# A change to a kernel

A Trainium2 kernel in Tile. Each change is traced through the code before it is run; then its result is given, and at the end why.

## The inputs

From the reference program:

~~~python
D_MODEL = 1024
BATCH = 1
SEQ = 512
DEPTH = 1
CONV_WIDTH = 512
CONV_K = 31
HGRN_HEADS = 4
HGRN_DK = 128
HGRN_DV = 128
HGRN_KW = HGRN_HEADS * HGRN_DK
HGRN_VW = HGRN_HEADS * HGRN_DV
CHUNK = 64
MEM_LEN = 256
XA_HEADS = 4
XA_HEAD_DIM = D_MODEL // XA_HEADS
N_GROUPS = 4
EXPERTS_PER_GROUP = 8
N_EXPERTS = N_GROUPS * EXPERTS_PER_GROUP
TOP_K = 2
D_FF = 512
EPS = 1e-6
ROUTER_BIAS_SCALE = 0.01
_COLS = (CONV_WIDTH, CONV_WIDTH, HGRN_KW, HGRN_KW, HGRN_VW, HGRN_VW, D_MODEL, D_MODEL)
IN_COLS = sum(_COLS)
SPLITS = [sum(_COLS[:i]) for i in range(1, len(_COLS))]
kernel_name = 'hybrid_conv_hgrn2_xattn_hmoe_layer'
_drawn_inputs = setup_inputs
def setup_inputs(seed: int = 0) -> dict:
    key = jax.random.key(seed)
    ks = iter(jax.random.split(key, 32))
    def nrm(shape, fan_in):
        return jax.random.normal(next(ks), shape, jnp.float32) * (fan_in ** -0.5)
    def gain(shape):
        return 1.0 + 0.02 * jax.random.normal(next(ks), shape, jnp.float32)
    def small(shape, scale):
        return scale * jax.random.normal(next(ks), shape, jnp.float32)
    L = DEPTH
    return {
        'x': jax.random.normal(next(ks), (BATCH, SEQ, D_MODEL), jnp.float32),
        'mem': jax.random.normal(next(ks), (BATCH, MEM_LEN, D_MODEL), jnp.float32),
        'norm_mix_g': gain((L, D_MODEL)),
        'w_in': nrm((L, D_MODEL, IN_COLS), D_MODEL),
        'conv_w': nrm((L, CONV_K, CONV_WIDTH), CONV_K),
        'conv_b': small((L, CONV_WIDTH), 0.02),
        'conv_ln_g': gain((L, CONV_WIDTH)),
        'conv_ln_b': small((L, CONV_WIDTH), 0.02),
        'conv_w_out': nrm((L, CONV_WIDTH, D_MODEL), CONV_WIDTH),
        'hgrn_lb_logits': small((L + 1, HGRN_KW), 0.5),
        'hgrn_onorm_g': gain((L, HGRN_DV)),
        'hgrn_w_out': nrm((L, HGRN_VW, D_MODEL), HGRN_VW),
        'w_mix_out': nrm((L, D_MODEL, D_MODEL), D_MODEL),
        'norm_xa_g': gain((L, D_MODEL)),
        'norm_mem_g': gain((L, D_MODEL)),
        'xa_w_q': nrm((L, D_MODEL, D_MODEL), D_MODEL),
        'xa_w_k': nrm((L, D_MODEL, D_MODEL), D_MODEL),
        'xa_w_v': nrm((L, D_MODEL, D_MODEL), D_MODEL),
        'xa_w_o': nrm((L, D_MODEL, D_MODEL), D_MODEL),
        'norm_ffn_g': gain((L, D_MODEL)),
        'router_group_w': nrm((L, D_MODEL, N_GROUPS), D_MODEL),
        'router_group_b': small((L, N_GROUPS), ROUTER_BIAS_SCALE),
        'router_expert_w': nrm((L, D_MODEL, N_EXPERTS), D_MODEL),
        'router_expert_b': small((L, N_EXPERTS), ROUTER_BIAS_SCALE),
        'moe_w_gate': nrm((L, N_EXPERTS, D_MODEL, D_FF), D_MODEL),
        'moe_w_up': nrm((L, N_EXPERTS, D_MODEL, D_FF), D_MODEL),
        'moe_w_down': nrm((L, N_EXPERTS, D_FF, D_MODEL), D_FF),
        'final_norm_g': gain((D_MODEL,)),
    }
def setup_inputs(seed=0):
    import zlib
    import numpy as np
    out = dict(_drawn_inputs(seed))
    spreads = {}
    factors = {'norm_mix_g': 3.029,
     'conv_b': 2.827,
     'conv_ln_g': 12.345,
     'conv_ln_b': 14.28,
     'hgrn_onorm_g': 5.244,
     'norm_xa_g': 8.0,
     'norm_mem_g': 4.897,
     'router_group_b': 44.264,
     'router_expert_b': 38.504,
     'final_norm_g': 9.73,
     'norm_ffn_g': 8.0}
    for name, (base, spread) in spreads.items():
        noise = np.random.default_rng([zlib.crc32(name.encode()), seed]).standard_normal(out[name].shape)
        drawn = base * np.exp(spread * noise) if base else spread * noise
        out[name] = jnp.asarray(drawn.astype(out[name].dtype))
    for name, factor in factors.items():
        out[name] = (out[name] * factor).astype(out[name].dtype)
    return out
~~~

## The kernel

This version passes the check below. Parts that the changes do not touch are left out, as marked.

~~~python
from contextlib import ExitStack
import numpy as np
import concourse.bacc as bacc
import concourse.bass as bass
import concourse.tile as tile
from concourse import bass_utils, mybir
from concourse._compat import with_exitstack
from concourse.bass import ds
F32 = mybir.dt.float32
F32R = mybir.dt.float32r
BF16 = mybir.dt.bfloat16
I32 = mybir.dt.int32
U8 = mybir.dt.uint8
AF = mybir.ActivationFunctionType
OP = mybir.AluOpType
# ... lines 16 to 18 left out
EPS = 1e-6
BIG = 1e30
T = 512
D = 1024
NB = 4
# ... lines 24 to 27 left out
NE = 32
FF = 512
LEVELS = (64, 32, 16, 8, 4, 2, 1)
NST = 4
# ... lines 32 to 46 left out
def free_size(ap):
    return int(np.prod(ap.shape[1:]))
# ... lines 49 to 54 left out
def pe_cost(out, kw):
    n = free_size(out)
    if kw.get("lhsT") is not None and kw["lhsT"].dtype == F32R:
        return 0.42 * n if n >= 256 else 213
    return 1.68 * n if kw.get("lhsT") is not None else 110
@with_exitstack
def tile_layer(ctx, tc, x, mem, norm_mix_g, w_in, conv_w, conv_b, conv_ln_g, conv_ln_b, conv_w_out,
# ... lines 62 to 68 left out
    V, S, G, PE = meters
# ... lines 70 to 73 left out
    w_in, conv_w, conv_w_out = w_in[0], conv_w[0], conv_w_out[0]
    hgrn_w_out, w_mix_out = hgrn_w_out[0], w_mix_out[0]
    xa_w_q, xa_w_k, xa_w_v, xa_w_o = xa_w_q[0], xa_w_k[0], xa_w_v[0], xa_w_o[0]
    moe_w_gate, moe_w_up, moe_w_down = moe_w_gate[0], moe_w_up[0], moe_w_down[0]
    const = ctx.enter_context(tc.tile_pool(name="const", bufs=1))
    keep = ctx.enter_context(tc.tile_pool(name="keep", bufs=1))
    pool = ctx.enter_context(tc.tile_pool(name="pool", bufs=3))
    psum = ctx.enter_context(tc.tile_pool(name="psum", bufs=8, space=PSUM))
    ctx.enter_context(tc.manual_schedule())
    def unit(name, dt=F32):
# ... lines 84 to 91 stand in the diff
    def plan_t(w, c0, ncols, nk):
        for c in range(c0, c0 + ncols, 256):
            for k in range(0, nk, 4):
                plan.append((w, k, 4, c, 256))
    def plan_n(w, c0, ncols):
        for c in range(c0, c0 + ncols, 512):
            for k in range(0, 8, 2):
                plan.append((w, k, 2, c, 512))
    raws, splits, used = [], [], [0]
    RAW, SPL, WIDE = 4, 3, 16
    extra = []
    def push_raw():
        i = len(raws)
        w, k, nk, c, n = plan[i]
        if i < WIDE:
            if i % 2 == 0:
                raws.append(unit("raw2"))
            else:
                raws.append(raws[i - 1])
# ... lines 111 to 116 left out
        raw = pool.tile([128, 1024], F32, name="raw", tag="raw", bufs=2)
        nc.sync.dma_start(out=raw.rearrange("p (k c) -> p k c", k=nk),
                          in_=w[k * 128:(k + nk) * 128, c:c + n].rearrange("(k p) c -> p k c", p=128))
        raws.append(raw)
    def push_split(lo_eng=None):
# ... lines 122 to 125 left out
        hi, lo = q4("wh", F32R, "wh"), q4("wl", F32R, "wl")
        raw = raws[i][:, i % 2 * 1024:][:, :1024] if i < WIDE else raws[i]
        S.copy(out=hi, in_=raw)
        (lo_eng or (V if i < WIDE and i % 2 else G)).tensor_tensor(out=lo, in0=raw, in1=hi.bitcast(F32), op=OP.subtract)
        splits.append(tuple(t.rearrange("p (k c) -> p k c", k=nk) for t in (hi, lo)))
# ... lines 131 to 154 left out
    def step(t):
        try:
            t[1] = next(t[0]) or 0
# ... lines 158 to 162 left out
        while threads if t is None else t in threads:
            step(t or threads[0])
    def start_thread(gen):
        t = [gen, 0]
        threads.append(t)
# ... lines 168 to 171 left out
    def mm3(ps, a, b, start, stop):
        if len(b[0].shape) == 3:
            ps = ps.rearrange("p (b t) -> p b t", t=128)
        PE.matmul(ps, lhsT=a[0], rhs=b[0], start=start, stop=False)
        PE.matmul(ps, lhsT=a[0], rhs=b[1], start=False, stop=False)
        PE.matmul(ps, lhsT=a[1], rhs=b[0], start=False, stop=stop)
    def gemm_t(ncols, nk, act, n, evac, parts=1, mid=None):
        for c in range(0, ncols, 256):
            pss = [bank("pt") for _ in range(2)]
            ws = []
            for kh in range(nk // 4):
                ws.append(chunk(SPL if parts == 1 else 2))
                for f in range(2):
                    if parts == 1:
                        for kk in range(4):
                            k = kh * 4 + kk
                            mm3(pss[f][:, :n], [t[:, kk, f * 128:(f + 1) * 128] for t in ws[kh]], act(k),
# ... lines 189 to 194 left out
            if parts > 1:
                m = n // parts
                for q in range(parts):
                    for f in range(2):
                        for k in range(nk):
                            mm3(pss[f][:, q * m:(q + 1) * m],
                                [t[:, k % 4, f * 128:(f + 1) * 128] for t in ws[k // 4]],
# ... lines 202 to 206 left out
    def gemm_n(act, blocks, evac, stagger=False, mid=None, after={}):
        pss = [bank("pn") for _ in range(blocks)]
# ... lines 209 to 213 left out
        for j in range(2 if stagger else 4):
            w = chunk()
            for b in range(blocks):
# ... lines 217 to 220 left out
            if j in after:
                after[j]()
        if stagger:
            ws = [chunk(2), chunk(2)]
            for b in range(blocks):
                for j in range(2):
                    part(2 + j, ws[j], b)
                    if j == 0 and b == blocks - 1:
# ... lines 229 to 232 left out
                if b == blocks - 1:
                    ahead(used[0])
    plan_t(xa_w_k, 0, D, 8)
    plan_n(xa_w_v, 0, D)
# ... lines 237 to 243 left out
    plan_t(w_in, 6 * 512, 2 * D, 8)
    plan_t(hgrn_w_out, 0, D, 4)
    plan_t(conv_w_out, 0, D, 4)
    plan_n(w_mix_out, 0, D)
    plan_t(xa_w_q, 0, D, 8)
    plan_n(xa_w_o, 0, D)
    xs = keep.tile([128, NB, D], F32, name="xs")
    memx = unit("memx").rearrange("p (b d) -> p b d", b=2)
    grow = q4("grow")
# ... lines 253 to 255 left out
    for _ in range(2):
        push_raw()
    gmix = q4("gmix")
    extra.append(lambda: nc.sync.dma_start(out=gmix, in_=norm_mix_g.to_broadcast([128, D])))
    for b in range(NB):
        extra.append(lambda b=b: nc.sync.dma_start(out=xs[:, b, :], in_=x[b * 128:(b + 1) * 128, :]))
# ... lines 262 to 274 left out
    ident = const.tile([128, 128], F32, name="ident")
    G.affine_select(ident, ones, pattern=[[1, 128]], compare_op=OP.is_equal, fill=0.0, base=0,
                    channel_multiplier=-1)
    identr = const.tile([128, 128], F32R, name="identr")
    V.tensor_copy(out=identr, in_=ident)
    onesr = const.tile([128, 128], F32R, name="onesr")
    V.tensor_copy(out=onesr, in_=ones)
    st = const.tile([128, 96], F32, name="st")
    def rsqrt_steps(v, y, t):
        V.tensor_scalar(y.bitcast(I32), v.bitcast(I32), 1, None, op0=OP.arith_shift_right)
        yield
        V.tensor_scalar(y.bitcast(I32), y.bitcast(I32), -1.0, float(0x5F3759DF), op0=OP.mult, op1=OP.add)
        yield
        for _ in range(3):
            V.scalar_tensor_tensor(t, y, -0.5, v, op0=OP.mult, op1=OP.mult)
            yield
            V.tensor_tensor(out=t, in0=t, in1=y, op=OP.mult)
            yield
            V.scalar_tensor_tensor(y, t, 1.5, y, op0=OP.add, op1=OP.mult)
            yield
    def rsqrt(ssq, y, t, n):
        V.tensor_scalar(ssq, ssq, 1.0 / n, EPS, op0=OP.mult, op1=OP.add)
        for _ in rsqrt_steps(ssq, y, t):
            pass
    def rsqrt_col(v, y, t, p):
        V.tensor_scalar(y.bitcast(I32), v.bitcast(I32), 1, None, op0=OP.arith_shift_right)
        yield
        V.tensor_scalar(y.bitcast(I32), y.bitcast(I32), -1.0, float(0x5F3759DF), op0=OP.mult, op1=OP.add)
        yield
        V.scalar_tensor_tensor(t, y, v, y, op0=OP.mult, op1=OP.mult)
        yield
        V.tensor_scalar(t, t, -0.5, 1.5, op0=OP.mult, op1=OP.add)
        yield
        V.tensor_tensor(out=y, in0=y, in1=t, op=OP.mult)
        yield
        V.scalar_tensor_tensor(t, y, v, y, op0=OP.mult, op1=OP.mult)
        yield
        V.tensor_scalar(p, t, 0.375, -1.25, op0=OP.mult, op1=OP.add)
        yield
        V.tensor_scalar(p, p, t, 1.875, op0=OP.mult, op1=OP.add)
        yield
        V.tensor_tensor(out=y, in0=y, in1=p, op=OP.mult)
        yield
# ... lines 318 to 325 left out
        ps = bank("px")
# ... lines 327 to 329 left out
        S.copy(out=dst_h, in_=pv)
        V.tensor_tensor(out=dst_l, in0=pv, in1=dst_h.bitcast(F32), op=OP.subtract)
# ... lines 332 to 335 left out
    V.tensor_copy(out=gmem, in_=pg[:, :8])
    sq = [q4("sq") for _ in range(2)]
# ... lines 338 to 354 left out
    vec_at, at, small = {}, 0, []
# ... lines 356 to 390 left out
    def prepare():
        yield from until("x")
        yield 20000
        for b in range(NB):
            sq = q4("sq")
# ... lines 396 to 398 left out
        for b in range(NB):
# ... lines 400 to 402 left out
            for k2 in range(2):
                sl = slice(b * 128, (b + 1) * 128)
# ... lines 405 to 409 left out
        V.tensor_copy(out=vecs, in_=pv[:, :32])
        V.tensor_scalar(taps, pv[:, 128:128 + TAPS * 4], 0.5, None, op0=OP.mult)
        lbe = tmp[:, 384:400]
        V.tensor_tensor(out=lbe[:, 8:12], in0=vec("lb0", 0, 4), in1=vec("lb1", 0, 4), op=OP.max)
        V.tensor_tensor(out=lbe[:, 0:4], in0=vec("lb0", 0, 4), in1=lbe[:, 8:12], op=OP.subtract)
        V.tensor_tensor(out=lbe[:, 4:8], in0=vec("lb1", 0, 4), in1=lbe[:, 8:12], op=OP.subtract)
        S.activation(lbe[:, 0:8], lbe[:, 0:8], AF.Exp)
        V.tensor_tensor(out=lbe[:, 12:16], in0=lbe[:, 0:4], in1=lbe[:, 4:8], op=OP.add)
# ... lines 418 to 425 left out
        G.iota(prow, pattern=[[1, 128]], base=0, channel_multiplier=0)
        G.iota(pcol, pattern=[[0, 128]], base=0, channel_multiplier=1)
        xr = tmp[:, 768:896].bitcast(I32)
        V.tensor_tensor(out=xr, in0=pcol, in1=prow, op=OP.bitwise_xor)
        V.tensor_tensor(out=trib, in0=prow, in1=pcol, op=OP.is_ge)
        caus, half = tmp[:, 896:1024], tmp[:, 1024:1152]
        V.tensor_tensor(out=caus, in0=prow, in1=pcol, op=OP.is_gt)
# ... lines 433 to 436 left out
        V.tensor_copy(out=masks[:, 7, :], in_=ident)
# ... lines 438 to 447 left out
        G.iota(it1, pattern=[[1, 128]], base=1, channel_multiplier=0, allow_small_or_imprecise_dtypes=True)
        G.iota(dn, pattern=[[-1, 4]], base=4, channel_multiplier=0, allow_small_or_imprecise_dtypes=True)
        V.tensor_scalar(dn, dn, BIG, None, op0=OP.mult)
        G.iota(e_row, pattern=[[1, 32]], base=0, channel_multiplier=0, allow_small_or_imprecise_dtypes=True)
        G.iota(e_col, pattern=[[0, 1]], base=0, channel_multiplier=1)
# ... lines 453 to 456 left out
        V.tensor_copy(out=kc[:, 0:1], in_=kc[:, 6:7].bitcast(I32))
        V.tensor_scalar(kc[:, 2:3], kc[:, 0:1], -1.0, 32.0, op0=OP.mult, op1=OP.add)
        V.tensor_scalar(kc[:, 3:4], kc[:, 0:1], -1e6, 1e6 * NST, op0=OP.mult, op1=OP.add)
        V.tensor_tensor(out=kc[:, 2:3], in0=kc[:, 2:3], in1=kc[:, 3:4], op=OP.max)
        V.memset(R2, 0.0)
        V.tensor_tensor(out=wr, in0=wr, in1=vec("ffn", 0, 8)[:, :, None].to_broadcast([128, 8, 36]), op=OP.mult)
# ... lines 463 to 475 left out
        V.tensor_tensor(out=keyT[:, i, :], in0=ps, in1=rmem, op=OP.mult)
# ... lines 477 to 502 left out
    def hgrn_state():
# ... lines 504 to 507 left out
        sq = q4("sq")
        for b in range(NB):
            po = bank("po")
            for h in range(NH):
                sl = slice(h * 128, (h + 1) * 128)
# ... lines 513 to 516 left out
            if b < NB - 1:
# ... lines 518 to 524 left out
                for h in range(NH):
                    sl = slice(h * 128, (h + 1) * 128)
# ... lines 527 to 535 left out
            for h in range(NH):
                S.activation(sq[:, :128], oN[:, b, h * 128:(h + 1) * 128], AF.Square,
                             accum_out=ssq[:, b * 4 + h:b * 4 + h + 1])
            yield now()
        rsqrt(ssq, y, t, 4 * 128)
        V.tensor_scalar(y, y, 0.5, None, op0=OP.mult)
# ... lines 542 to 552 left out
            V.scalar_tensor_tensor(gT[:, h, :], ps, vec("on", 0), gT[:, h, :], op0=OP.mult, op1=OP.mult)
# ... lines 554 to 611 left out
        V.tensor_tensor(out=kevb, in0=cvb[:, :, 127:128].to_broadcast([128, 16, 128]), in1=cvb, op=OP.subtract)
        S.activation(ke, ke, AF.Exp)
        yield from scores(6, prev, prev, at)
        V.tensor_copy(out=elast, in_=qe.rearrange("p c (n t) -> p (c n) t", t=128)[:, :, 127])
        V.tensor_tensor(out=qe, in0=qe, in1=qT, op=OP.mult)
        yield
        V.tensor_tensor(out=ke, in0=ke, in1=kT, op=OP.mult)
# ... lines 619 to 625 left out
        ps = bank(name)
# ... lines 627 to 630 left out
    def conv():
# ... lines 632 to 654 left out
        S.activation(mu, pmu, AF.Copy, scale=1.0 / CW)
        sq = u4("sq")
# ... lines 657 to 668 left out
        V.tensor_copy(out=v, in_=pvar)
        yield
        V.tensor_scalar(v, v, 1.0 / CW, EPS, op0=OP.mult, op1=OP.add)
        V.tensor_scalar(y.bitcast(I32), v.bitcast(I32), 1, None, op0=OP.arith_shift_right)
        V.tensor_scalar(y.bitcast(I32), y.bitcast(I32), -1.0, float(0x5F3759DF), op0=OP.mult, op1=OP.add)
        yield
        for _ in range(3):
# ... lines 676 to 679 left out
        for c in range(6):
            if c < 4:
                V.tensor_tensor(out=cv[:, c, :], in0=cv[:, c, :], in1=y, op=OP.mult)
                V.tensor_scalar(cv[:, c, :], cv[:, c, :], hv[:, c:c + 1], hv[:, 4 + c:5 + c], op0=OP.mult, op1=OP.add)
                S.activation(sq[:, c, :], cv[:, c, :], AF.Tanh)
            if 0 < c < 5:
                V.scalar_tensor_tensor(cv[:, c - 1, :], sq[:, c - 1, :], 1.0, cv[:, c - 1, :], op0=OP.add, op1=OP.mult)
# ... lines 687 to 692 left out
    for c in range(2):
        def ev_cg(i, ps):
            S.activation(uT[:, 2 * c + i, :], ps, AF.Tanh, scale=0.5)
# ... lines 696 to 706 left out
    def ev_gate(i, ps):
# ... lines 708 to 710 left out
        S.activation(gates[w][i // 4][:, i % 4, :], ps, AF.Tanh, scale=0.5)
    gemm_t(2 * D, 8, act_h, T, ev_gate)
# ... lines 713 to 715 left out
        V.scalar_tensor_tensor(t, t, 1.0, ps, op0=OP.add, op1=OP.mult)
    gemm_t(D, 4, lambda k: (ohl[0][:, k, :], ohl[1][:, k, :]), T, ev_rec)
    drain()
    mT = act_pair("m")
    def ev_conv(i, ps):
        t0, t1 = (gates[w][i // 4][:, i % 4, :] for w in range(2))
        V.scalar_tensor_tensor(t0, t0, 1.0, ps, op0=OP.add, op1=OP.mult)
        V.tensor_tensor(out=t0, in0=t0, in1=t1, op=OP.add)
        h, l = (mT[j][i // 4][:, i % 4, :] for j in range(2))
        S.copy(out=h, in_=t0)
        G.tensor_tensor(out=l, in0=t0, in1=h.bitcast(F32), op=OP.subtract)
    gemm_t(D, 4, lambda k: (chl[0][:, k, :], chl[1][:, k, :]), T, ev_conv)
    gxa = q4("gxa")
    nc.sync.dma_start(out=gxa, in_=norm_xa_g.to_broadcast([128, D]))
    h2T = [[unit("h2", F32R).rearrange("p (b k t) -> p b k t", b=4, k=4) for _ in range(2)] for _ in range(2)]
    def resid(b, c, ps, half, col):
        t = xs[:, b, c * 512:(c + 1) * 512]
        V.scalar_tensor_tensor(t, ps, half, t, op0=OP.mult, op1=OP.add)
        sq = q4("sq")
        S.activation(sq[:, :512], t, AF.Square, accum_out=st[:, col + 4 * c + b:col + 4 * c + b + 1])
    xg = [unit("xg").rearrange("p (b d) -> p b d", b=NB) for _ in range(2)]
# ... lines 737 to 741 left out
    def h2_first():
        for b in range(NB):
            gained(b, 0, G)
        yield now() + 5000
        for b in range(NB):
            h2_piece(b, 0)
            yield now()
    gemm_n(taker(mT), NB, lambda b, ps: resid(b, 0, ps, 0.5, 64))
# ... lines 750 to 756 left out
    def split_kv(h):
        t = unit("kv", F32R).rearrange("p (i two m) -> p i two m", i=4, two=2)
# ... lines 759 to 763 left out
    gemm_n(taker(mT), NB, ev_mix, stagger=True)
    drain()
    dump("x1", xs)
    rq, nrq = st[:, 80:84], st[:, 84:88]
    def rest_of_h2():
        h2_piece(3, 1)
        V.tensor_tensor(out=st[:, 64:68], in0=st[:, 64:68], in1=st[:, 68:72], op=OP.add)
        rsqrt(st[:, 64:68], rq, st[:, 72:76], D)
        V.tensor_scalar(nrq, rq, -1.0 / 16.0, None, op0=OP.mult)
        V.tensor_scalar(rq, rq, 1.0 / 16.0, None, op0=OP.mult)
    mx, sm = st[:, 0:16], st[:, 16:32]
# ... lines 775 to 778 left out
    def scores(h, q2):
        Ps = q4("P").rearrange("p (b m) -> p b m", b=4)
        for b2 in range(2):
            ps = bank("psc")
# ... lines 783 to 791 left out
            for j in range(2):
                b = b2 * 2 + j
                S.activation(Ps[:, b, :], pv3[:, j, :], AF.Exp, scale=rq[:, b:b + 1],
                             bias=mx[:, a + j:a + j + 1], accum_out=sm[:, a + j:a + j + 1])
        V.reciprocal(sm[:, h * 4:h * 4 + 4], sm[:, h * 4:h * 4 + 4])
        V.tensor_tensor(out=Ps, in0=Ps,
                        in1=sm[:, h * 4:h * 4 + 4, None].to_broadcast([128, 4, 256]), op=OP.mult)
        return Ps
    def probs_t(h, Ps):
        PT[h] = unit("PT", F32R).rearrange("p (i c t) -> p i c t", i=2, c=2)
        for mc in range(2):
            ps = bank("ppt")
            for b in range(NB):
                PE.transpose(ps[:, b * 128:(b + 1) * 128], Ps[:, b, mc * 128:(mc + 1) * 128], ident)
            S.copy(out=PT[h][:, 0, mc, :], in_=ps)
            V.tensor_tensor(out=PT[h][:, 1, mc, :], in0=ps, in1=PT[h][:, 0, mc, :].bitcast(F32), op=OP.subtract)
    def pv_out(h):
        for k in range(2):
            i = h * 2 + k
            ps = bank("pot")
# ... lines 812 to 818 left out
    for h in range(NH):
        q2 = [q4("q2", F32R).rearrange("p (k t) -> p k t", k=2) for _ in range(2)]
# ... lines 821 to 829 left out
        Ps[h] = scores(h, q2)
        if h < NH - 1:
            split_kv(h + 1)
        if h > 0:
            pv_out(h - 1)
    eviews = [w.rearrange("e (p k) c -> e p (k c)", k=k) for w, k in ((moe_w_gate, 8), (moe_w_up, 8), (moe_w_down, 4))]
    heavy = [[(NE - 1 - i, 32), (NST + i, 96)] for i in range(HEAVY)]
    mids = [*range(2, NST), *range(NST + HEAVY, NST + HEAVY + MIDS)]
    light = list(range(NST + HEAVY + MIDS, NE - HEAVY))
    triple = [[(mids[i], 64), (light[2 * i], 32), (light[2 * i + 1], 32)] for i in range(len(light) // 2)]
# ... lines 840 to 846 stand in the diff
        res, s0 = [], 0
        for j, (o, cap) in enumerate(blocks[p]):
            off = 0
            while off < cap:
                n = 32 if s0 % 64 or cap - off < 64 else 64
                res.append((s0, n, j, off))
                s0, off = s0 + n, off + n
        return res
    def slots(p):
        return sum(cap for o, cap in blocks[p])
    eidx = [None] * NE
    loaded = {}
    def load_unit(src, i, name):
        u = unit(name)
        n = 2048 if nload[0] < 6 * NE - 1 else 1024
        for c in range(0, 2048, n):
            nc.sync.dma_start(out=u[:, c:c + n], in_=src[:, i * 2048 + c:i * 2048 + c + n])
        return u
    def load_halves(src, i, name):
# ... lines 866 to 872 stand in the diff
    def rows_of(u, kk, n):
# ... lines 874 to 881 stand in the diff
        for p, blk in enumerate(blocks):
            for w in range(3):
                loaded[p, w] = [[] for _ in blk]
        for p, blk in enumerate(blocks):
            order = [(p, w, i, j) for w in range(3) for i in range(2) for j in range(len(blk))]
            if p == 0:
                late = order.pop()
            if p == 1:
                g0, g1, u0, u1, d0, d1 = order[0::3]
                order = [*EARLY[:2], d0, late, g0, d1, EARLY[2], g1, u0, u1, EARLY[3], *order[1::3], *order[2::3]]
            for q, w, i, j in order:
                if p > 1 and (q, w, i, j) in EARLY:
                    continue
                o = blocks[q][j][0]
# ... lines 896 to 902 stand in the diff
        14: ("wh", "wl"), 15: ("x", "raw"), 18: ("wh", "wl"), 19: ("wh", "wl"), 20: ("o", "o")}
    def load_ahead(n):
        while nload[0] < min(n, 6 * NE):
            next(loads)
            nload[0] += 1
    hb0 = unit("hb").rearrange("p (k t) -> p k t", k=4)
    G.memset(hb0[:, 0, 0:1], 0.0)
    for i in range(2, 12, 2):
        extra.append(lambda i=i: load_ahead(i))
    gemm_n(taker(oT), NB, lambda b, ps: resid(b, 0, ps, 1.0, 32),
           after={0: lambda: probs_t(3, Ps[3]), 1: lambda: pv_out(3)})
    plT, pl = bank("plT"), bank("pl")
    rtmp = q4("rtmp")
    rat = [0]
    def rt(*shape):
        n = int(np.prod(shape))
# ... lines 919 to 921 left out
        if len(shape) == 2:
            a = a.rearrange("p (a b) -> p a b", a=shape[0])
# ... lines 924 to 926 left out
    def x2_t(b, half):
        ps = bank("px")
        for k in range(4):
            PE.transpose(ps[:, k * 128:(k + 1) * 128], xs[:, b, (half * 4 + k) * 128:(half * 4 + k + 1) * 128], ident)
        return ps
    def half0():
        for b in range(NB):
# ... lines 934 to 936 left out
        for k in range(4):
            PE.matmul(plT[:36, :], lhsT=wr[:, k, :], rhs=hb0[:, k, :], start=k == 0, stop=False, skip_group_check=True)
    def turned(b):
        ps = x2_t(b, 1)
        hb1[b] = q4("hb1")
        S.copy(out=hb1[b][:, 0:512], in_=ps)
    def logits(b):
        sl = slice(b * 128, (b + 1) * 128)
        for k in range(4):
            PE.matmul(plT[:36, sl], lhsT=wr[:, 4 + k, :], rhs=hb1[b][:, k * 128:(k + 1) * 128], start=False,
                      stop=k == 3, skip_group_check=True)
        S.copy(out=hb1[b][:36, 512:640], in_=plT[:36, sl])
    def logits_back(b):
        PE.transpose(pl[:, b * 36:(b + 1) * 36], hb1[b][:36, 512:640], ident[:36, :36])
    def factor(b):
        v, y, t, p = (st[:, c + b:c + b + 1] for c in (32, 36, 40, 44))
        V.scalar_tensor_tensor(v, y, 1.0 / D, v, op0=OP.mult, op1=OP.add)
        yield
        yield from rsqrt_col(v, y, t, p)
# ... lines 956 to 960 left out
    def route(b):
# ... lines 962 to 964 left out
        V.scalar_tensor_tensor(lg[:, b, :], pl[:, b * 36:(b + 1) * 36], st[:, 36 + b:37 + b], br,
                               op0=OP.mult, op1=OP.add)
        yield
        V.tensor_reduce(out=col(gm), in_=gl[:, b], axis=AX.X, op=OP.max)
# ... lines 969 to 971 left out
        V.tensor_reduce(out=col(kg), in_=gsel[:, b], axis=AX.X, op=OP.max)
# ... lines 973 to 977 left out
        V.max(out=top[:, b], in_=em[:, b])
        yield
        V.tensor_scalar(eq[:, b], em[:, b], v1, None, op0=OP.is_equal)
        V.tensor_scalar(col(quota), v1, v0, 1.0, op0=OP.is_equal, op1=OP.add)
# ... lines 982 to 988 left out
    def go_on(gens, n=99):
        for _ in range(n):
            for g in gens:
                next(g, None)
    def ev_o(b, ps):
        if b == 0:
            V.tensor_scalar(st[:, 32:36], st[:, 32:36], 1.0 / D, EPS, op0=OP.mult, op1=OP.add)
        if b == 3:
            go_on(ch[0:1], 1)
# ... lines 998 to 1000 left out
        if b == 1:
            go_on(ch[0:2], 10)
        if b == 2:
            go_on(ch[0:1], 4)
    def mid_o(b):
# ... lines 1006 to 1009 left out
        if b > 1:
            logits_back(b - 2)
            go_on(ch[0:1] if b == 2 else ch[1:3], 6)
    ppos = bank("ppos")
# ... lines 1014 to 1018 left out
        V.tensor_tensor(out=PC[:, b, 0:32], in0=ppos[:, b * 32:(b + 1) * 32], in1=Mb[:, b], op=OP.mult)
        yield
    OHB = pool.tile([128, 1024], F32, name="OH", tag="raw", bufs=2).rearrange("p (i b s) -> p i b s", i=2, b=4)
    def one_hot(p, pc):
        OH = OHt[p] = OHB[:, p % 2]
        s0 = 0
        for o, n in blocks[p]:
            V.tensor_tensor(out=OH[:, :, s0:s0 + n], in0=it1[:, None, :n].to_broadcast([128, 4, n]),
                            in1=pc[:, :, o:o + 1].to_broadcast([128, 4, n]), op=OP.is_equal)
            s0 += n
        if s0 < 128:
            V.memset(OH[:, :, s0:], 0.0)
    def xt_rows(XT, ps, k):
        V.tensor_tensor(out=XT[:, k:k + 4, :], in0=ps.rearrange("p (k s) -> p k s", k=4),
                        in1=gfn[:, k:k + 4, None].to_broadcast([128, 4, 128]), op=OP.mult)
    def xt_tile():
        return side("XT").rearrange("p (k s) -> p k s", k=8)
    def gather(OH):
        XT = xt_tile()
        for k in range(8):
            if k % 4 == 0:
                ps = bank("pd")
            sl = slice(k % 4 * 128, k % 4 * 128 + 128)
            for b in range(NB):
                PE.matmul(ps[:, sl], lhsT=xs[:, b, k::8], rhs=OH[:, b, :],
                          start=b == 0, stop=b == NB - 1)
            if k % 4 == 3:
                xt_rows(XT, ps, k - 3)
        return XT
    OHt, XTt = {0: OHB[:, 0]}, {0: xt_tile()}
    g0 = [bank("pd") for _ in range(2)]
    def gather0(b):
        V.tensor_tensor(out=OHt[0][:, b].rearrange("p (j s) -> p j s", j=2),
                        in0=it1[:, None, :64].to_broadcast([128, 2, 64]),
                        in1=PC[:, b, 0:2, None].to_broadcast([128, 2, 64]), op=OP.is_equal)
        yield
        for k in range(8):
            PE.matmul(g0[k // 4][:, k % 4 * 128:k % 4 * 128 + 128], lhsT=xs[:, b, k::8],
                      rhs=OHt[0][:, b, :], start=b == 0 and k % 4 == 0, stop=b == NB - 1, skip_group_check=True)
            if b == NB - 1 and k % 4 == 3:
# ... lines 1059 to 1061 left out
    def chain(b):
        yield from factor(b)
        yield from route(b)
        yield from positions(b)
        yield from gather0(b)
    ch = [chain(b) for b in range(NB)]
    start_thread(half0())
    gemm_n(taker(oT), NB, ev_o, stagger=True, mid=mid_o)
    turned(3)
    logits_back(2)
    go_on(ch[0:3], 2)
    go_on(ch[1:3], 2)
    go_on(ch[0:1], 1)
    go_on(ch[1:2], 1)
    logits(3)
    go_on(ch[2:4], 2)
    go_on(ch[1:4], 2)
    logits_back(3)
    go_on(ch[0:4], 1)
    go_on(ch[2:4], 4)
    go_on(ch[2:4], 1)
    go_on(ch[2:3], 1)
    go_on(ch[1:2])
    go_on(ch[3:4], 3)
    go_on(ch[2:4], 2)
    go_on(ch[2:3], 1)
    go_on(ch[3:4], 6)
    go_on(ch[2:4])
    load_ahead(21)
    dump("x2", xs)
    if upto < 2:
        for b in range(NB):
            nc.sync.dma_start(out=out[b * 128:(b + 1) * 128, :], in_=xs[:, b, :])
        return
    for b in range(NB):
        PE.matmul(ppos[:, 128:160], lhsT=onesb, rhs=Mb[:, b, :], start=b == 0, stop=b == NB - 1)
    pcnt = bank("pcnt")
    for b in range(NB):
        for j in range(2):
            PE.matmul(pcnt[j * 32:(j + 1) * 32, :1], lhsT=Mb[:, b, :], rhs=onesb[:, :1], start=b == 0, stop=b == NB - 1)
    def order():
# ... lines 1103 to 1106 left out
        V.tensor_scalar(krk, krow, kc[:, 1:2], 0.0, op0=OP.is_gt, op1=OP.add, accum_out=kc[:, 4:5])
        for j in range(2):
            sl = slice(j * 32, (j + 1) * 32)
            V.tensor_scalar(R2[sl, sl], e_row[sl, :], kc[sl, 4:5], None, op0=OP.is_equal)
        V.tensor_copy(out=kc[:, 5:6], in_=pcnt[:64, :1])
    def combine_weights():
        ex, c0 = rt(4), rt(4)
        V.tensor_tensor(out=gex, in0=gl, in1=gm[:, :, None].to_broadcast([128, 4, 4]), op=OP.subtract)
        V.tensor_tensor(out=em, in0=em, in1=top[:, :, 0:1].to_broadcast([128, 4, 32]), op=OP.subtract)
        V.tensor_scalar(em, em, -1000.0, None, op0=OP.max)
        V.tensor_tensor(out=ex, in0=top[:, :, 1], in1=top[:, :, 0], op=OP.subtract)
# ... lines 1118 to 1120 left out
        V.tensor_reduce(out=gs, in_=gex, axis=AX.X, op=OP.add)
        V.scalar_tensor_tensor(c0, ex, 1.0, gs, op0=OP.add, op1=OP.mult)
        V.reciprocal(c0, c0)
        V.tensor_tensor(out=em, in0=em, in1=Mb, op=OP.mult)
        V.tensor_tensor(out=PC[:, :, 32:64], in0=em, in1=c0[:, :, None].to_broadcast([128, 4, 32]), op=OP.mult)
    def ordered_ids():
        pid = bank("pid")
# ... lines 1128 to 1131 left out
    def ordered():
        pct = bank("pct")
        for b in range(NB):
            PE.transpose(pct[:64, b * 128:(b + 1) * 128], PC[:, b, :], ident)
        pcs = q4("pcs")
        S.copy(out=pcs[:64, :512], in_=pct[:64, :])
        ppc = bank("ppc")
        for b in range(NB):
            PE.matmul(ppc[:, b * 64:(b + 1) * 64], lhsT=pcs[:64, b * 128:(b + 1) * 128], rhs=R2, start=True, stop=True)
        V.tensor_copy(out=PCo, in_=ppc[:, :256].rearrange("p (b e) -> p b e", b=4))
    def past_caps():
        t = q4("ext")[0:1, :]
# ... lines 1144 to 1146 left out
        V.memset(capr[:, NST:NST + HEAVY], 96.0)
        V.memset(capr[:, NST + HEAVY + MIDS:], 32.0)
# ... lines 1149 to 1160 left out
        V.tensor_reduce(out=to, in_=dv, axis=AX.X, op=OP.add)
        V.tensor_scalar(to, to, float(NE - 1), None, op0=OP.min)
        V.tensor_tensor(out=dv, in0=dv, in1=nex[:, None, :].to_broadcast([1, NTL, 32]), op=OP.mult)
        V.tensor_reduce(out=tb, in_=dv, axis=AX.X, op=OP.add)
        V.tensor_tensor(out=tb, in0=jt, in1=tb, op=OP.subtract)
        V.tensor_scalar(tb, tb, 128.0, None, op0=OP.mult)
        V.tensor_tensor(out=dv, in0=to[:, :, None].to_broadcast([1, NTL, 32]),
                        in1=e_row[0:1, None, :].to_broadcast([1, NTL, 32]), op=OP.is_equal)
        V.tensor_tensor(out=dv, in0=dv, in1=capr[:, None, :].to_broadcast([1, NTL, 32]), op=OP.mult)
        V.tensor_reduce(out=tc_, in_=dv, axis=AX.X, op=OP.add)
# ... lines 1171 to 1178 stand in the diff
        return accs[b]
    def turned_oh(OH):
        ps = bank("pst")
        for b in range(NB):
            PE.transpose(ps[:, b * 128:(b + 1) * 128], OH[:, b, :], ident)
        oht = q4("oht", F32R)[:, :512]
        S.copy(out=oht, in_=ps)
        return oht
    def token_cols(p, n):
        wc = pool.tile([128, 16], F32, name="wc", tag="wc", bufs=2).rearrange("p (b j) -> p b j", b=4)
        for j in range(n):
            o = blocks[p][j][0]
            V.tensor_copy(out=wc[:, :, j:j + 1], in_=PCo[:, :, 32 + o:33 + o])
        V.tensor_copy(out=wc[:, :, n:n + 1], in_=st[:, 36:40, None])
        return wc
    def slot_cols(p, n, wc=None):
        OH = OHt[p]
        if wc is None:
            wc = token_cols(p, n)
        pw = bank("pw")
        for s0 in range(0, slots(p), 64):
            for b in range(NB):
                PE.matmul(pw[s0:s0 + 64, 0:n + 1], lhsT=OH[:, b, s0:s0 + 64], rhs=wc[:, b, 0:n + 1],
                          start=b == 0, stop=b == NB - 1)
        wsl = pool.tile([128, 8], F32, name="wsl", tag="wsl", bufs=6)
        V.tensor_copy(out=wsl[:slots(p), 1:2], in_=pw[:slots(p), n:n + 1])
        RS[p] = wsl[:, 1:2]
        if n:
            for s0, m, j, off in segments(p):
                V.tensor_copy(out=wsl[s0:s0 + m, 0:1], in_=pw[s0:s0 + m, j:j + 1])
            WS[p] = wsl[:, 0:1]
    def proj(p, which, mid=None):
        ws = loaded[p, which]
        XT = XTt[p]
        ps = bank("pg")
        order = [(k, sg) for k in range(8) for sg in segments(p)]
        if p < 2:
            order.sort(key=lambda u: (u[0] // 4, p and -u[1][0], u[1]))
        for i, (k, (s0, n, j, off)) in enumerate(order):
            w = rows_of(ws[j][k // 4], k % 4, 4)
            PE.matmul(ps[s0:s0 + n, :], lhsT=XT[:, k, s0:s0 + n], rhs=w, start=k == 0, stop=k == 7)
# ... lines 1220 to 1222 left out
    def hidden(sg, hd, n=128):
        ph = bank("ph")
        for k in range(4):
            PE.transpose(ph[:, k * n:(k + 1) * n], sg[:n, k::4], ident[:n, :n])
        S.copy(out=hd[:, :4 * n], in_=ph[:, :4 * n])
    def weighted(pys, wsl, n=128):
        yh, yl = q4("yh", F32R, "wh"), q4("yl", F32R, "wl")
        for hf in range(2):
            sl = slice(hf * 512, (hf + 1) * 512)
            S.activation(yh[:n, sl], pys[hf][:n], AF.Copy, scale=wsl[:n])
# ... lines 1233 to 1239 stand in the diff
        segs = segments(p)
        order = [(k, hf, sg) for k in range(4) for hf in range(2) for sg in segs]
# ... lines 1242 to 1252 stand in the diff
                sl = slice(hf * 512, (hf + 1) * 512)
# ... lines 1254 to 1277 stand in the diff
        oht = turned_oh(OH)
        pw = bank("pw")
        for b in range(NB):
# ... lines 1281 to 1292 stand in the diff
        S.activation(sg, proj1(0), AF.Silu, scale=wsl[:, 1:2])
        V.scalar_tensor_tensor(sg, proj1(1), wsl[:, 1:2], sg, op0=OP.mult, op1=OP.mult)
        hidden(sg, hd)
        pys = []
# ... lines 1297 to 1306 stand in the diff
            ps = bank("pgf")
            PE.matmul(ps, lhsT=ident[0:1, 0:1].to_broadcast([1, 128]), rhs=row[:, hf * 512:(hf + 1) * 512],
                      start=True, stop=True)
            S.copy(out=gfin[:, hf * 512:(hf + 1) * 512], in_=ps)
        return gfin
    def known():
        ordered_ids()
        slot_cols(0, 0)
        combine_weights()
        load_ahead(28)
    order()
    for p in range(nblk):
        if p == nblk - 1:
            grow = q4("grow", tag="wl")[0:1, :]
            nc.scalar.dma_start(out=grow, in_=final_norm_g[None, :])
            ntile = nc.values_load(tli[0:1, 2 * NTL:2 * NTL + 1], min_val=0, max_val=NTL)
        if p:
            load_ahead(6 * sum(len(blk) for blk in blocks[:p + 1]) + 16)
        if p and p + 1 < nblk:
            one_hot(p + 1, PCo)
            wc = token_cols(p + 1, len(blocks[p + 1]))
        t = q4("sghd")
        sg, hd = t[:, :512], t[:, 512:]
        n = slots(p)
        pg = proj(p, 0, None if p else known)
        S.activation(sg[:n], pg[:n], AF.Silu, scale=RS[p][:n])
        if p and p + 1 < nblk:
            slot_cols(p + 1, len(blocks[p + 1]), wc)
        if p > 1:
            combine(OHT[p - 1], Y[p - 1])
        if p == nblk - 1:
            OHT[p] = turned_oh(OHt[p])
            gfin = gain_rows(grow)
        pu = proj(p, 1)
        V.scalar_tensor_tensor(sg[:n], pu[:n], RS[p][:n], sg[:n], op0=OP.mult, op1=OP.mult)
        if p == 1:
            combine(OHT[0], Y[0])
        if p:
            if 1 < p < nblk - 1:
                XTt[p + 1] = gather(OHt[p + 1])
# ... lines 1347 to 1353 stand in the diff
                past_caps()
        else:
            ordered()
            hidden(sg, hd, n)
            one_hot(p + 1, PCo)
            OHT[p] = turned_oh(OHt[p])
            slot_cols(p, len(blocks[p]))
            wc = token_cols(p + 1, len(blocks[p + 1]))
# ... lines 1362 to 1402 stand in the diff
          "router_expert_w", "router_expert_b", "moe_w_gate", "moe_w_up", "moe_w_down", "final_norm_g")
def kernel(**inputs):
    nc = bacc.Bacc("TRN2", target_bir_lowering=False, num_devices=1)
    arrays, aps = {}, []
    for name in INPUTS:
        a = np.ascontiguousarray(inputs[name])
        arrays[f"in_{name}_dram"] = a
        aps.append(nc.dram_tensor(f"in_{name}_dram", a.shape, mybir.dt.from_np(a.dtype), kind="ExternalInput").ap())
    o = nc.dram_tensor("out_0_dram", (1, T, D), F32, kind="ExternalOutput").ap()
    with tile.TileContext(nc) as tc:
# ... lines 1413 to 1415 left out
~~~

## The check

Each version is built for the chip and then run in the instruction-level simulator with its race detector on. The run must end, and the outputs must be finite and agree with the reference within bounds. A version can fail by a data race, a semaphore race, a deadlock, NaN or inf, wrong values, a read of memory that it has not written, or a refusal by the build. The simulator fills memory that was never written with NaN and refuses most reads of bytes that still belong to an earlier tile. Tile gives a tile its slot at its first write; tiles of one tag take their slots in the order in which the code first writes them, while other ready work may be reordered; a deadlock over slots is found when the kernel is built. The race detector takes semaphore waits and drains, with what follows from them, as order. Queue order serves between TensorE's matmuls and transposes, except in the row-tile case below; on another engine it does not order a compute instruction's write after an earlier compute instruction's read, whatever the distance. It also counts as data races, when nothing orders them, two engines on one PSUM bank and 32-partition quadrant, reads included; two matmuls from different row tiles of one tiling mode into one bank and quadrant; and two Pool instructions in which different Q7 cores both read or both write the same 16 partitions, the cores being counted from each operand's start partition. A wait on an engine's compute instruction covers its earlier compute instructions. Most reads of SBUF or PSUM bytes last written under another tensor's name are refused, padding included.

## Change 1, to the kernel above

~~~diff
--- before.py
+++ after.py
@@ -84,8 +84,9 @@
         return pool.tile([128, 2048], dt, name=name, tag="u", bufs=16)
     def side(name):
         return pool.tile([128, 1024], F32, name=name, tag="x", bufs=2)
+    BUFS = {"o": 4, "x": 2, "raw": 2, "wh": 3, "wl": 3}
     def q4(name, dt=F32, tag="o"):
-        return pool.tile([128, 1024], dt, name=name, tag=tag, bufs=4 if tag == "o" else 3)
+        return pool.tile([128, 1024], dt, name=name, tag=tag, bufs=BUFS[tag])
     def bank(name):
         return psum.tile([128, 512], F32, name=name, tag="b")
     plan = []
@@ -840,7 +841,7 @@
     rest = [(o, 64) for o in mids[len(triple):]]
     rest = [rest[i:i + 2] for i in range(0, len(rest), 2)]
     t, h, r = (iter(v) for v in (triple, heavy, rest[::-1]))
-    blocks = [[(0, 64), (1, 64)]] + [next({"t": t, "h": h, "r": r}[c]) for c in "tthrhtrhtrhrt"]
+    blocks = [[(0, 64), (1, 64)]] + [next({"t": t, "h": h, "r": r}[c]) for c in "tthrthrhtrhrt"]
     assert sorted(o for blk in blocks for o, cap in blk) == list(range(NE))
     nblk = len(blocks)
     def segments(p):
@@ -866,7 +867,7 @@
         ts = []
         for h in range(2):
             tag = HALVES[nload[0]][h]
-            ts.append(pool.tile([128, 1024], F32, name=name, tag=tag, bufs={"o": 4, "x": 2, "raw": 2}.get(tag, 3)))
+            ts.append(q4(name, tag=tag))
             c = i * 2048 + h * 1024
             nc.sync.dma_start(out=ts[h], in_=src[:, c:c + 1024])
         return ts
@@ -874,8 +875,7 @@
         if isinstance(u, list):
             u, kk, n = u[kk // (n // 2)], kk % (n // 2), n // 2
         return u.rearrange("p (k c) -> p k c", k=n)[:, kk, :]
-    def expert_src(which, o):
-        e = o if o < NST else eidx[o]
+    def expert_src(which, e):
         v = eviews[which]
         return v[e] if isinstance(e, int) else v[ds(e, 1)].rearrange("e p c -> p (e c)")
     def loader():
@@ -896,7 +896,7 @@
                 if o >= NST and eidx[o] is None:
                     eidx[o] = nc.values_load(ids[0:1, o:o + 1], engines=[SP], min_val=0, max_val=NE - 1)
                 load = load_halves if nload[0] in HALVES else load_unit
-                loaded[q, w][j].append(load(expert_src(w, o), i, "w" + "gud"[w]))
+                loaded[q, w][j].append(load(expert_src(w, o if o < NST else eidx[o]), i, "w" + "gud"[w]))
                 yield
     EARLY = [(2, w, i, 0) for w in range(2) for i in range(2)]
     loads, nload, HALVES = loader(), [0], {
@@ -1171,8 +1171,7 @@
         V.tensor_tensor(out=tb, in0=tb, in1=tc_, op=OP.add)
         V.tensor_copy(out=tli[:, 0:2 * NTL], in_=tf[:, NTL:3 * NTL])
         V.tensor_copy(out=tli[:, 2 * NTL:], in_=endx[:, NE - 1:NE])
-    accs = [pool.tile([128, 1024], F32, name="acc", tag=tag, bufs=bufs)
-            for tag, bufs in (("wh", 3), ("wl", 3), ("raw", 2), ("o", 4))]
+    accs = [q4("acc", tag=tag) for tag in ("wh", "wl", "raw", "o")]
     begun = []
     Y, OHT, WS, RS = {}, {}, {}, {}
     def acc(b):
@@ -1233,7 +1232,7 @@
             V.scalar_tensor_tensor(yl[:n, sl], pys[hf][:n], wsl[:n], yh[:n, sl].bitcast(F32),
                                    op0=OP.mult, op1=OP.subtract)
         return yh[:n], yl[:n]
-    def down(p, hd):
+    def down(p, hd, between=None):
         nw = slots(p)
         ws = loaded[p, 2]
         pys = [bank("py") for _ in range(2)]
@@ -1242,11 +1241,13 @@
         if p == nblk - 1:
             order = [u for sg in segs for u in order if u[0] < 2 and u[2] == sg] + \
                 [u for u in order if u[0] > 1 and u[2] == segs[0]] + [u for u in order if u[0] > 1 and u[2] != segs[0]]
-        for k, hf, (s0, n, j, off) in order:
+        for i, (k, hf, (s0, n, j, off)) in enumerate(order):
+            if between and i and i % 4 == 0:
+                between(i // 4)
             w = rows_of(ws[j][k // 2], k % 2, 2)[:, hf * 512:(hf + 1) * 512]
             PE.matmul(pys[hf][s0:s0 + n, :], lhsT=hd[:, k * nw + s0:k * nw + s0 + n], rhs=w, start=k == 0, stop=k == 3)
         return weighted(pys, WS[p], nw)
-    def combine(oht, y, after=None):
+    def combine(oht, y):
         for b in range(NB):
             for hf in range(2):
                 ps = bank("pc")
@@ -1254,24 +1255,23 @@
                 for i in range(2):
                     PE.matmul(ps, lhsT=oht[:y[i].shape[0], b * 128:(b + 1) * 128], rhs=y[i][:, sl], start=i == 0, stop=i == 1)
                 V.tensor_tensor(out=acc(b)[:, sl], in0=ps, in1=acc(b)[:, sl] if begun else xs[:, b, sl], op=OP.add)
-                if after:
-                    after(b, hf)
         begun.append(1)
     def past(ntile):
         with tc.For_i(0, ntile, 1) as j:
             past_block(j)
+            finish({})
     def past_block(j):
         oj = nc.values_load(tli[0:1, ds(j, 1)], engines=[SP, DVE], min_val=0, max_val=NE - 1)
         bj = nc.values_load(tli[0:1, ds(j + NTL, 1)], engines=[DVE], min_val=0, max_val=T)
         ej = nc.values_load(ids[0:1, ds(oj, 1)], engines=[SP], min_val=0, max_val=NE - 1)
-        it6 = side("it6")
+        it6 = unit("it6")
         G.iota(it6[:, :640], pattern=[[1, 640]], base=1, channel_multiplier=0, allow_small_or_imprecise_dtypes=True)
         pj = pool.tile([128, 16], F32, name="pj", tag="wc", bufs=2)
         pjw = pj[:, 4:12].rearrange("p (b j) -> p b j", j=2)
         V.tensor_copy(out=pj[:, 0:4, None], in_=PCo[:, :, ds(oj, 1)])
         V.tensor_copy(out=pjw[:, :, 0:1], in_=PCo[:, :, ds(oj + 32, 1)])
         V.tensor_copy(out=pjw[:, :, 1:2], in_=st[:, 36:40, None])
-        OH = pool.tile([128, 1024], F32, name="OH", tag="raw", bufs=2)[:, :512].rearrange("p (b s) -> p b s", b=4)
+        OH = OHB[:, nblk % 2]
         V.tensor_tensor(out=OH, in0=it6[:, ds(bj, 128)][:, None, :].to_broadcast([128, 4, 128]),
                         in1=pj[:, 0:4, None].to_broadcast([128, 4, 128]), op=OP.is_equal)
         XT = gather(OH)
@@ -1281,12 +1281,11 @@
             PE.matmul(pw[:, :2], lhsT=OH[:, b, :], rhs=pjw[:, b, :], start=b == 0, stop=b == NB - 1)
         wsl = pool.tile([128, 8], F32, name="wsl", tag="wsl", bufs=6)
         V.tensor_copy(out=wsl[:, 0:2], in_=pw[:, :2])
-        ws = [[load_unit(v[ds(ej, 1)].rearrange("e p c -> p (e c)"), i, "w") for i in range(2)] for v in eviews]
+        ws = [[load_unit(expert_src(w, ej), i, "w") for i in range(2)] for w in range(3)]
         def proj1(which):
             ps = bank("pg")
             for k in range(8):
-                w = ws[which][k // 4].rearrange("p (k c) -> p k c", k=4)[:, k % 4, :]
-                PE.matmul(ps, lhsT=XT[:, k, :], rhs=w, start=k == 0, stop=k == 7)
+                PE.matmul(ps, lhsT=XT[:, k, :], rhs=rows_of(ws[which][k // 4], k % 4, 4), start=k == 0, stop=k == 7)
             return ps
         t = q4("sghd")
         sg, hd = t[:, :512], t[:, 512:]
@@ -1297,10 +1296,53 @@
         for hf in range(2):
             ps = bank("py")
             for k in range(4):
-                w = ws[2][k // 2].rearrange("p (k c) -> p k c", k=2)[:, k % 2, hf * 512:(hf + 1) * 512]
+                w = rows_of(ws[2][k // 2], k % 2, 2)[:, hf * 512:(hf + 1) * 512]
                 PE.matmul(ps, lhsT=hd[:, k * 128:(k + 1) * 128], rhs=w, start=k == 0, stop=k == 3)
             pys.append(ps)
         combine(oht, weighted(pys, wsl[:, 0:1]))
+    sums = {}
+    def begin(sums, b, hf):
+        sums[b, hf] = bank("fin")
+        PE.matmul(sums[b, hf], lhsT=ident, rhs=acc(b)[:, hf * 512:(hf + 1) * 512], start=True, stop=False,
+                  skip_group_check=True)
+    def begin_some(i):
+        for b, hf in ((0, 0), (1, 0), (0, 1), (1, 1), (2, 0), (2, 1))[2 * i - 2:2 * i]:
+            begin(sums, b, hf)
+    def final_factor(b):
+        h0, h1, v, y, t, p = (st[:, c + b:c + b + 1] for c in (0, 4, 8, 12, 16, 20))
+        V.scalar_tensor_tensor(v, h0, EPS, h1, op0=OP.add, op1=OP.add)
+        yield
+        yield from rsqrt_col(v, y, t, p)
+    def finish(sums):
+        oht, y = OHT[nblk - 1], Y[nblk - 1]
+        fin = [final_factor(b) for b in range(NB)]
+        rb2, sq = [unit("res") for _ in range(2)], unit("sq")
+        rb = [rb2[b // 2][:, b % 2 * D:][:, :D] for b in range(NB)]
+        def store(b, hf):
+            sl = slice(hf * 512, (hf + 1) * 512)
+            V.scalar_tensor_tensor(rb[b][:, sl], sums[b, hf], st[:, 12 + b:13 + b], gfin[:, sl], op0=OP.mult, op1=OP.mult)
+            nc.sync.dma_start(out=out[b * 128:(b + 1) * 128, sl], in_=rb[b][:, sl])
+        for b in range(NB):
+            for hf in range(2):
+                if (b, hf) not in sums:
+                    begin(sums, b, hf)
+                for i in range(2):
+                    PE.matmul(sums[b, hf], lhsT=oht[:y[i].shape[0], b * 128:(b + 1) * 128],
+                              rhs=y[i][:, hf * 512:(hf + 1) * 512], start=False, stop=i == 1, skip_group_check=True)
+                S.activation(sq[:, :512], sums[b, hf], AF.Square, scale=D ** -0.5,
+                             accum_out=st[:, 4 * hf + b:4 * hf + b + 1])
+        go_on(fin[0:1], 6)
+        go_on(fin[0:2], 4)
+        store(0, 0)
+        go_on(fin[1:2], 2)
+        store(0, 1)
+        go_on(fin[1:3])
+        store(1, 0)
+        store(1, 1)
+        go_on(fin[3:4])
+        for b in (2, 3):
+            store(b, 0)
+            store(b, 1)
     def gain_rows(row):
         gfin = unit("gfin")[:, :D]
         for hf in range(2):
@@ -1347,7 +1389,7 @@
             hidden(sg, hd, n)
             if p < nblk - 1:
                 OHT[p] = turned_oh(OHt[p])
-            Y[p] = down(p, hd)
+            Y[p] = down(p, hd, begin_some if p == nblk - 1 else None)
             if p == 1:
                 XTt[2] = gather(OHt[2])
             if p == 3:
@@ -1362,41 +1404,8 @@
             Y[p] = down(p, hd)
             slot_cols(p + 1, len(blocks[p + 1]), wc)
             XTt[p + 1] = gather(OHt[p + 1])
+    finish(sums)
     past(ntile)
-    res = [unit("res").rearrange("p (b d) -> p b d", b=2) for _ in range(2)]
-    def norm2(b):
-        v, t1, y, t = (st[:, c + b:c + b + 2] for c in (0, 4, 8, 12))
-        V.scalar_tensor_tensor(v, t1, 1.0, v, op0=OP.mult, op1=OP.add)
-        yield
-        V.tensor_scalar(v, v, 1.0 / D, EPS, op0=OP.mult, op1=OP.add)
-        yield
-        yield from rsqrt_steps(v, y, t)
-    fin = [norm2(0), norm2(2)]
-    def store(b):
-        rb, a = res[b // 2][:, b % 2, :], st[:, 8 + b:9 + b]
-        if b == 3:
-            V.scalar_tensor_tensor(rb, acc(b), a, gfin, op0=OP.mult, op1=OP.mult)
-        elif b == 1:
-            V.tensor_scalar(rb, rb, a, None, op0=OP.mult)
-        else:
-            S.activation(rb, rb, AF.Copy, scale=a)
-        nc.sync.dma_start(out=out[b * 128:(b + 1) * 128, :], in_=rb)
-    def last(b, hf):
-        sl = slice(hf * 512, (hf + 1) * 512)
-        t = q4("sq", tag="wl")
-        S.activation(t[:, :512], acc(b)[:, sl], AF.Square, accum_out=st[:, 4 * hf + b:4 * hf + b + 1])
-        if b < 3:
-            G.tensor_tensor(out=res[b // 2][:, b % 2, sl], in0=acc(b)[:, sl], in1=gfin[:, sl], op=OP.mult)
-        if b * 2 + hf >= 5:
-            go_on(fin[0:1], 2 if b == 2 else 1)
-    combine(OHT[nblk - 1], Y[nblk - 1], last)
-    go_on(fin[0:1], 5)
-    go_on(fin, 12)
-    store(0)
-    store(1)
-    go_on(fin)
-    store(2)
-    store(3)
 INPUTS = ("x", "mem", "norm_mix_g", "w_in", "conv_w", "conv_b", "conv_ln_g", "conv_ln_b", "conv_w_out",
           "hgrn_lb_logits", "hgrn_onorm_g", "hgrn_w_out", "w_mix_out", "norm_xa_g", "norm_mem_g",
           "xa_w_q", "xa_w_k", "xa_w_v", "xa_w_o", "norm_ffn_g", "router_group_w", "router_group_b",
~~~

### Trace

1. The hunks in order.
- `BUFS` and `q4`: slot counts now come from a dict. Tags o 4, x 2, raw 2, wh 3, wl 3.
- Block string: "tthrhtrhtrhrt" becomes "tthrthrhtrhrt".
- `load_halves`, `accs`: tiles now come through `q4`.
- `expert_src`: takes an expert index; the caller passes `o if o < NST else eidx[o]`.
- `down`: optional callback `between`. `combine`: loses `after`.
- `past`: each trip also runs `finish({})`. `past_block`: `it6` moves to tag u, OH becomes `OHB[:, nblk % 2]`, weights use `rows_of`.
- New `begin`, `begin_some`, `final_factor`, `finish`: up to 8 "fin" banks, three units, `st` columns 0 to 23.
- Tail: `finish(sums)` then `past(ntile)`; the old combine, norm and store tail is removed.

2. Slot counts. Does `q4` change any? The old `load_halves` used o 4, x 2, raw 2, otherwise 3; the old `accs` used wh 3, wl 3, raw 2, o 4. All equal `BUFS`, and the shape is [128, 1024] F32 throughout. No tag changes size.

3. Block order. Both strings hold 5 t, 4 h and 4 r, so the assert on all experts holds and nblk = 14. Positions 1 to 4 stay t, t, h, r, so `EARLY` and the `HALVES` keys (14 to 20) see the same loads. Position 5 becomes t and 6 becomes h. Does the prefetch choke? A t has 3 experts and 18 units against 16 slots; its gates free six units before its downs are needed, and two t blocks already stand adjacent at positions 1 and 2. At p = 12 the call brings block 13 to 16 of its 18 units; the last two wait for weights that block 13's gate releases. The loads drain in order.

4. Last block's `down`. Block 13 is t, with caps 64, 32, 32 and segments (0,64), (64,32), (96,32). `order` has 4·2·3 = 24 entries. `between` runs at i = 4, 8, 12, 16, 20 with 1 to 5. `begin_some(1)` takes (0,0),(1,0); 2 takes (0,1),(1,1); 3 takes (2,0),(2,1); 4 and 5 slice past the end and do nothing. Banks: py 2 plus fin 6 = 8 of 8. Are pg, pu, ph, pst, pgf free by then? Each has its reader (`S.activation`, `V.scalar_tensor_tensor`, `S.copy`) issued before `down`, and none of those readers waits on `down`. The pool is exactly full but not stuck.

5. `finish(sums)` needs (3,0) and (3,1). The two py banks are read by `weighted` at the end of `down`, before `finish`. After that no bank is requested until the eight stores. No cycle.

6. Accumulation. `begin` issues an fp32 matmul with ident and `start=True`, then two F32R matmuls with `start=False`. Could another start clear the bits? Each sum owns a whole bank, and the Trainium skill (PSUM) says a first matmul clears only its own 2 KiB bank on the written quadrants. The py matmuls interleaved with it write other banks. All of these contract 128 rows (`y[i].shape[0]` = slots = 128), so there are no differing row tiles. The result is acc + OHT·(yh + yl).

7. Is acc complete at `begin_some`? At p = 13, `combine(OHT[p - 1], Y[p - 1])` runs before `proj(p, 1)`; p = 1 combined block 0. So acc holds xs plus blocks 0 to 12, and block 13 enters only through `finish`. Each block is counted once.

8. Inside the loop `finish({})` rebuilds from acc, which `past_block`'s `combine` has increased, and adds block 13 afresh. Since block 13 is never written to acc, repeated trips do not double it. With ntile = 0 the first `finish` already wrote the output; otherwise the last trip overwrites it with the full sum.

9. Tiles alive across the loop. Tag o: acc, OHT[13], new oht, new sghd = 4 of 4. wh: acc, yh of 13, new yh = 3 of 3; wl likewise, as grow ends at `gain_rows`. raw: acc and OHB = 2 of 2, and the old third OH tile is gone. x: XT only. u: gfin, it6, 6 weights, res 2, sq = 11 of 16. Each tag fits.

10. OHB: 14 % 2 = 0, so the loop writes `OHB[:, 0]`. Its last reader was block 12's work; OHT[13] was made from half 1 already. The write covers [128, 4, 128] fully before `gather` and `turned_oh` read. `it6` writes 640 columns and is read at bj up to 512 plus 128 = 640, so no unwritten byte is touched.

11. Norm arithmetic. Square with scale D^-0.5 gives x²/D; the two halves land in `st` 0+b and 4+b, as written outputs like `resid`'s. v = (h0 + EPS) + h1. `final_factor` needs 10 nexts: one for v, nine from `rsqrt_col`. Row 0 gets 6 + 4 = 10 before `store(0, 0)`. Row 1 gets 4, 2, then 99; row 2 finishes in that call; row 3 in its own. Every factor is written before its store. `rsqrt_col`: a seed error near 3.4 % falls to about 2e-3 after one Newton step, then cubically to about 1e-8. Columns 36:40, read by the loop as `st[:, 36:40]`, are outside 0 to 23.

12. Operands. `store` has one PSUM input and gfin in SBUF, output SBUF: legal, as the skill allows VectorE one PSUM tensor input. `rb` slices are 1024 of 2048 and each half is written before its DMA.

13. Bank collisions. ScalarE reads each fin bank, then VectorE reads it. `store(b, ·)` uses `st[:, 12+b]`, derived from both Squares of row b, so a wait on ScalarE's later Square stands before both stores.

14. DRAM write after write: the first `finish` and the loop store to the same `out` rows. Is it ordered? Tile tracks write-after-write dependencies, and the back edge drains with an all-engine barrier, so trips are separated. Tracking of `out` between the first `finish` and loop entry is not visible in the printed lines; the Trainium skill says DMAs through one queue are not ordered by it. It matters only when ntile > 0, and nothing printed shows a missing wait.

15. `gfin` and `ntile` are set at p = 13 before use. No definite fault remains. The riskiest new access is the eight-bank use around `down`, closed by `weighted` reading both py banks before `finish` asks for the last two. The residual doubt is the repeated output store. The forecast is a pass.

Verdict before the run: it passes the check (chance of passing: 80 in 100).

### Result

The version passed the check.

## Why change 1 passed

A near version deadlocked:

~~~text
DeadlockException: Deadlock detected!
Tile sq_7640 (needed by I-7641, InstActivation from kernel.py::45) is waiting for a slot of tag 'raw' of pool 'pool' (bufs=2); all of that tag's slots are held by OH_4103, acc_4497.
If the tiles on a line above must be live at the same time, raise bufs= for their tag or give some of them another tag.
  line 1421, in kernel: with tile.TileContext(nc) as tc:
~~~

From that version to this one:

~~~diff
--- before.py
+++ after.py
@@ -1265,5 +1265,5 @@
         bj = nc.values_load(tli[0:1, ds(j + NTL, 1)], engines=[DVE], min_val=0, max_val=T)
         ej = nc.values_load(ids[0:1, ds(oj, 1)], engines=[SP], min_val=0, max_val=NE - 1)
-        it6 = q4("it6", tag="raw")
+        it6 = unit("it6")
         G.iota(it6[:, :640], pattern=[[1, 640]], base=1, channel_multiplier=0, allow_small_or_imprecise_dtypes=True)
         pj = pool.tile([128, 16], F32, name="pj", tag="wc", bufs=2)
@@ -1317,5 +1317,6 @@
         oht, y = OHT[nblk - 1], Y[nblk - 1]
         fin = [final_factor(b) for b in range(NB)]
-        rb = [q4("res", tag=tag) for tag in ("o", "o", "x", "x")]
+        rb2, sq = [unit("res") for _ in range(2)], unit("sq")
+        rb = [rb2[b // 2][:, b % 2 * D:][:, :D] for b in range(NB)]
         def store(b, hf):
             sl = slice(hf * 512, (hf + 1) * 512)
@@ -1329,5 +1330,4 @@
                     PE.matmul(sums[b, hf], lhsT=oht[:y[i].shape[0], b * 128:(b + 1) * 128],
                               rhs=y[i][:, hf * 512:(hf + 1) * 512], start=False, stop=i == 1, skip_group_check=True)
-                sq = q4("sq", tag="raw")
                 S.activation(sq[:, :512], sums[b, hf], AF.Square, scale=D ** -0.5,
                              accum_out=st[:, 4 * hf + b:4 * hf + b + 1])
~~~

The place nearest to breaking is tag `raw`, which has two slots (`"raw": 2`). After the last block both stay live: `OHB`, because `past_block` now writes `OH = OHB[:, nblk % 2]`, and the third tile of `accs`, which `past_block`'s `combine` and the `finish({})` after it read again. `finish` also needs a scratch for the Square output. Here that is `unit("sq")`, one tile of tag `u` with 16 slots, and `it6 = unit("it6")` is on `u` too, so `raw` never needs a third slot.

The near version took the scratch with `sq = q4("sq", tag="raw")` inside the loop of `finish`. The message says that sq_7640 waits for a slot of `raw` (bufs=2), held by OH_4103 and acc_4497. Neither can be released before code that comes after that Square, so no slot can come free. OH_4103 is likely `OHB`, the only tile of that name and tag in the printed code. `it6` stood on `raw` there as well and would likely have met the same two holders (not run). The rule, from the message and the code: tiles live together must not outnumber their tag's bufs.

On a chip. No chip run of this version is shown, and a pass in the simulator leaves that open.

The trace in hindsight. The forecast was right. Step 9 decided it: it counted `raw` at "2 of 2", acc and OHB, put it6, res and sq on `u` at 11 of 16, and so closed the place where the near version stuck. Step 15 called the eight banks riskiest; that count holds, 2 py and 6 fin, but the near version broke on slots. Step 14 left open the order of the first output stores against the loop's; the pass settles it, for the simulator only, if the loop ran at least once, and the trip count of that run is not printed. Step 9's `o` count takes earlier tiles such as `rtmp` as released, which rests partly on left-out lines; the pass bears it out.

To carry over. When a change makes an old tile live longer, as `OHB` does by being reused inside `past_block`, add up every tile of its tag that is live at each new allocation and compare that with the tag's bufs.
